# Start-up of the norm gains and parameter table: first gain on its own path, remaining rows loaded by the Pool queue and transposed after the first product, activation table preloaded

A Trainium2 kernel in raw Bass, reviewed for correctness before it was run.

## The reference

~~~python
import jax, jax.numpy as jnp
from jax import lax
import numpy as np
D_MODEL = 2048
BATCH = 1
SEQ = 256
DEPTH = 1
CHUNK = 64
N_MEM = 256
RMS_EPS = 1e-6
RW_HEADS = 16
RW_HEAD_DIM = 64
RW_WIDTH = RW_HEADS * RW_HEAD_DIM
RW_DECAY_LORA = 64
RW_AAA_LORA = 64
RW_GATE_LORA = 160
RW_GN_EPS = 64e-5
RW_COLS = 3 * RW_WIDTH + RW_DECAY_LORA + RW_AAA_LORA + RW_GATE_LORA
GDN_QK_HEADS = 4
GDN_V_HEADS = 8
GDN_HEAD_DIM = 128
GDN_QK_WIDTH = GDN_QK_HEADS * GDN_HEAD_DIM
GDN_V_WIDTH = GDN_V_HEADS * GDN_HEAD_DIM
GDN_CONV = 4
GDN_CONV_CH = 2 * GDN_QK_WIDTH + GDN_V_WIDTH
GDN_COLS = GDN_CONV_CH + GDN_V_WIDTH + 2 * GDN_V_HEADS
N_BRANCH = 2
BRANCH_WIDTH = 1024
GATE_COLS = N_BRANCH * D_MODEL
IN_COLS = RW_COLS + GDN_COLS + GATE_COLS
MEM_HEADS = 4
MEM_HEAD_DIM = D_MODEL // MEM_HEADS
D_FF = 5632
kernel_name = "rwkv7_gdn_macaron_hybrid"
def _split(t, sizes):
    return jnp.split(t, [int(s) for s in np.cumsum(sizes)[:-1]], axis=-1)
def _rmsnorm(x, g, eps=RMS_EPS):
    xf = x.astype(jnp.float32)
    y = xf * lax.rsqrt(jnp.mean(xf * xf, axis=-1, keepdims=True) + eps)
    return (y * g.astype(jnp.float32)).astype(x.dtype)
def _l2norm(x, eps=1e-6):
    xf = x.astype(jnp.float32)
    return xf * lax.rsqrt(jnp.sum(xf * xf, axis=-1, keepdims=True) + eps)
def _swiglu_ffn(x, norm_g, w_gate, w_up, w_down):
    h = _rmsnorm(x, norm_g)
    return (jax.nn.silu(h @ w_gate) * (h @ w_up)) @ w_down
def _token_shift(x):
    return jnp.pad(x, ((0, 0), (1, 0), (0, 0)))[:, :-1]
def _causal_depthwise_conv(x, w):
    K, C = w.shape
    return lax.conv_general_dilated(
        x, w[:, None, :], window_strides=(1,), padding=[(K - 1, 0)],
        dimension_numbers=("NWC", "WIO", "NWC"), feature_group_count=C)
def _rwkv7_recurrence(r, w, k, v, a, b):
    B_, T, H, N = r.shape
    def step(S, inp):
        r_t, w_t, k_t, v_t, a_t, b_t = inp
        sa = jnp.einsum("bhij,bhj->bhi", S, a_t)
        S = S * w_t[:, :, None, :] + sa[..., None] * b_t[:, :, None, :] + v_t[..., None] * k_t[:, :, None, :]
        return S, jnp.einsum("bhij,bhj->bhi", S, r_t)
    xs = tuple(jnp.moveaxis(t, 1, 0) for t in (r, w, k, v, a, b))
    _, y = lax.scan(step, jnp.zeros((B_, H, N, N), jnp.float32), xs)
    return jnp.moveaxis(y, 0, 1)
def _rwkv7_branch(cols, shift_mu, w0, w2, a0, a2, g2, k_k, k_a, r_k, ln_w, ln_b):
    B_, T, _ = cols.shape
    cols = cols + (_token_shift(cols) - cols) * shift_mu
    r, k, v, wl, al, gl = _split(cols, (RW_WIDTH, RW_WIDTH, RW_WIDTH, RW_DECAY_LORA, RW_AAA_LORA, RW_GATE_LORA))
    w_log = -jax.nn.softplus(-(w0 + jnp.tanh(wl) @ w2)) - 0.5
    a = jax.nn.sigmoid(a0 + al @ a2)
    g = jax.nn.sigmoid(gl) @ g2
    def heads(t):
        return t.reshape(B_, T, RW_HEADS, RW_HEAD_DIM).astype(jnp.float32)
    kk = _l2norm(heads(k * k_k))
    k = k * (1 + (a - 1) * k_a)
    r_h, k_h, v_h, a_h = heads(r), heads(k), heads(v), heads(a)
    decay = jnp.exp(-jnp.exp(heads(w_log)))
    y = _rwkv7_recurrence(r_h, decay, k_h, v_h, -kk, kk * a_h)
    mu = jnp.mean(y, axis=-1, keepdims=True)
    var = jnp.mean(jnp.square(y - mu), axis=-1, keepdims=True)
    y = ((y - mu) * lax.rsqrt(var + RW_GN_EPS)).reshape(B_, T, RW_WIDTH)
    y = y * ln_w.astype(jnp.float32) + ln_b.astype(jnp.float32)
    bonus = jnp.sum(r_h * k_h * r_k.astype(jnp.float32), axis=-1, keepdims=True) * v_h
    y = y + bonus.reshape(B_, T, RW_WIDTH)
    return (y * g.astype(jnp.float32)).astype(cols.dtype)
def _chunked_gated_delta_rule(q, k, v, g, beta):
    B_, T, H, Dk = q.shape
    Dv = v.shape[-1]
    nc = T // CHUNK
    def to_chunks(t):
        return t.reshape((B_, nc, CHUNK, H) + t.shape[3:]).swapaxes(2, 3)
    q, k, v, g, beta = map(to_chunks, (q, k, v, g, beta))
    gc = jnp.cumsum(g, axis=-1)
    idx = jnp.arange(CHUNK)
    lower = idx[:, None] >= idx[None, :]
    strict = idx[:, None] > idx[None, :]
    diff = gc[..., :, None] - gc[..., None, :]
    decay = jnp.where(lower, jnp.exp(jnp.where(lower, diff, 0.0)), 0.0)
    k_beta = k * beta[..., None]
    v_beta = v * beta[..., None]
    m = jnp.where(strict, jnp.einsum("bnhid,bnhjd->bnhij", k_beta, k) * decay, 0.0)
    tri = m + jnp.eye(CHUNK, dtype=m.dtype)
    u = lax.linalg.triangular_solve(tri, v_beta, left_side=True, lower=True, unit_diagonal=True)
    w = lax.linalg.triangular_solve(tri, k_beta * jnp.exp(gc)[..., None], left_side=True, lower=True, unit_diagonal=True)
    a_qk = jnp.where(lower, jnp.einsum("bnhid,bnhjd->bnhij", q, k) * decay, 0.0)
    def step(S, inp):
        q_c, k_c, u_c, w_c, a_c, gc_c = inp
        v_new = u_c - jnp.einsum("bhld,bhde->bhle", w_c, S)
        o = (jnp.einsum("bhld,bhde->bhle", q_c * jnp.exp(gc_c)[..., None], S)
             + jnp.einsum("bhij,bhje->bhie", a_c, v_new))
        g_last = gc_c[..., -1]
        S = (S * jnp.exp(g_last)[..., None, None]
             + jnp.einsum("bhld,bhle->bhde", k_c * jnp.exp(g_last[..., None] - gc_c)[..., None], v_new))
        return S, o
    xs = tuple(jnp.moveaxis(t, 1, 0) for t in (q, k, u, w, a_qk, gc))
    _, o = lax.scan(step, jnp.zeros((B_, H, Dk, Dv), jnp.float32), xs)
    return o.transpose(1, 0, 3, 2, 4).reshape(B_, T, H, Dv)
def _gdn_branch(cols, conv_w, a_log, dt_bias, norm_w):
    B_, T, _ = cols.shape
    qkv, z, b_raw, a_raw = _split(cols, (GDN_CONV_CH, GDN_V_WIDTH, GDN_V_HEADS, GDN_V_HEADS))
    qkv = jax.nn.silu(_causal_depthwise_conv(qkv.astype(jnp.float32), conv_w.astype(jnp.float32)))
    q, k, v = _split(qkv, (GDN_QK_WIDTH, GDN_QK_WIDTH, GDN_V_WIDTH))
    rep = GDN_V_HEADS // GDN_QK_HEADS
    q = jnp.repeat(_l2norm(q.reshape(B_, T, GDN_QK_HEADS, GDN_HEAD_DIM)), rep, axis=2) * (GDN_HEAD_DIM ** -0.5)
    k = jnp.repeat(_l2norm(k.reshape(B_, T, GDN_QK_HEADS, GDN_HEAD_DIM)), rep, axis=2)
    v = v.reshape(B_, T, GDN_V_HEADS, GDN_HEAD_DIM)
    beta = jax.nn.sigmoid(b_raw.astype(jnp.float32))
    g = -jnp.exp(a_log.astype(jnp.float32)) * jax.nn.softplus(a_raw.astype(jnp.float32) + dt_bias.astype(jnp.float32))
    o = _chunked_gated_delta_rule(q, k, v, g, beta)
    z = z.reshape(B_, T, GDN_V_HEADS, GDN_HEAD_DIM).astype(jnp.float32)
    o = o * lax.rsqrt(jnp.mean(o * o, axis=-1, keepdims=True) + RMS_EPS) * norm_w.astype(jnp.float32) * jax.nn.silu(z)
    return o.reshape(B_, T, GDN_V_WIDTH).astype(cols.dtype)
def _memory_cross_attention(h, mem, q_norm, kv_norm, w_mq, w_mk, w_mv, w_mo):
    B_, T, _ = h.shape
    hq = _rmsnorm(h, q_norm)
    mkv = _rmsnorm(mem, kv_norm)
    q = (hq @ w_mq).reshape(B_, T, MEM_HEADS, MEM_HEAD_DIM)
    k = (mkv @ w_mk).reshape(B_, -1, MEM_HEADS, MEM_HEAD_DIM)
    v = (mkv @ w_mv).reshape(B_, -1, MEM_HEADS, MEM_HEAD_DIM)
    s = jnp.einsum("bthd,bmhd->bhtm", q, k).astype(jnp.float32) * (MEM_HEAD_DIM ** -0.5)
    p = jax.nn.softmax(s, axis=-1).astype(v.dtype)
    o = jnp.einsum("bhtm,bmhd->bthd", p, v).reshape(B_, T, D_MODEL)
    return o @ w_mo
def setup_inputs(seed: int = 0) -> dict:
    key = jax.random.key(seed)
    ks = iter(jax.random.split(key, 48))
    L = DEPTH
    def nrm(shape, scale):
        return jax.random.normal(next(ks), shape, jnp.float32) * scale
    def gain(shape):
        return 1.0 + nrm(shape, 0.02)
    def unif(shape, lo, hi):
        return jax.random.uniform(next(ks), shape, jnp.float32, lo, hi)
    dt = jnp.exp(unif((L, GDN_V_HEADS), float(np.log(1e-3)), float(np.log(1e-1))))
    return {
        "x": nrm((BATCH, SEQ, D_MODEL), 1.0),
        "mem": nrm((BATCH, N_MEM, D_MODEL), 1.0),
        "ffn1_norm": gain((L, D_MODEL)),
        "ffn1_w_gate": nrm((L, D_MODEL, D_FF), D_MODEL ** -0.5),
        "ffn1_w_up": nrm((L, D_MODEL, D_FF), D_MODEL ** -0.5),
        "ffn1_w_down": nrm((L, D_FF, D_MODEL), D_FF ** -0.5),
        "mix_norm": gain((L, D_MODEL)),
        "w_in": nrm((L, D_MODEL, IN_COLS), D_MODEL ** -0.5),
        "rw_shift_mu": unif((L, RW_COLS), 0.0, 1.0),
        "rw_w0": unif((L, RW_WIDTH), -6.0, -1.0),
        "rw_w2": nrm((L, RW_DECAY_LORA, RW_WIDTH), 0.1 * RW_DECAY_LORA ** -0.5),
        "rw_a0": nrm((L, RW_WIDTH), 0.1),
        "rw_a2": nrm((L, RW_AAA_LORA, RW_WIDTH), 0.1 * RW_AAA_LORA ** -0.5),
        "rw_g2": nrm((L, RW_GATE_LORA, RW_WIDTH), RW_GATE_LORA ** -0.5),
        "rw_k_k": 0.85 + nrm((L, RW_WIDTH), 0.02),
        "rw_k_a": 1.0 + nrm((L, RW_WIDTH), 0.02),
        "rw_r_k": nrm((L, RW_HEADS, RW_HEAD_DIM), 0.1),
        "rw_ln_w": gain((L, RW_WIDTH)),
        "rw_ln_b": nrm((L, RW_WIDTH), 0.01),
        "gdn_conv_w": nrm((L, GDN_CONV, GDN_CONV_CH), GDN_CONV ** -0.5),
        "gdn_a_log": jnp.log(unif((L, GDN_V_HEADS), 1.0, 16.0)),
        "gdn_dt_bias": dt + jnp.log(-jnp.expm1(-dt)),
        "gdn_norm_w": gain((L, GDN_HEAD_DIM)),
        "w_lift": nrm((L, N_BRANCH, BRANCH_WIDTH, D_MODEL), BRANCH_WIDTH ** -0.5),
        "w_out": nrm((L, D_MODEL, D_MODEL), D_MODEL ** -0.5),
        "mem_q_norm": gain((L, D_MODEL)),
        "mem_kv_norm": gain((L, D_MODEL)),
        "w_mq": nrm((L, D_MODEL, D_MODEL), D_MODEL ** -0.5),
        "w_mk": nrm((L, D_MODEL, D_MODEL), D_MODEL ** -0.5),
        "w_mv": nrm((L, D_MODEL, D_MODEL), D_MODEL ** -0.5),
        "w_mo": nrm((L, D_MODEL, D_MODEL), D_MODEL ** -0.5),
        "ffn2_norm": gain((L, D_MODEL)),
        "ffn2_w_gate": nrm((L, D_MODEL, D_FF), D_MODEL ** -0.5),
        "ffn2_w_up": nrm((L, D_MODEL, D_FF), D_MODEL ** -0.5),
        "ffn2_w_down": nrm((L, D_FF, D_MODEL), D_FF ** -0.5),
        "final_norm": gain((D_MODEL,)),
    }
def reference(x, mem, ffn1_norm, ffn1_w_gate, ffn1_w_up, ffn1_w_down,
              mix_norm, w_in, rw_shift_mu, rw_w0, rw_w2, rw_a0, rw_a2, rw_g2,
              rw_k_k, rw_k_a, rw_r_k, rw_ln_w, rw_ln_b,
              gdn_conv_w, gdn_a_log, gdn_dt_bias, gdn_norm_w,
              w_lift, w_out,
              mem_q_norm, mem_kv_norm, w_mq, w_mk, w_mv, w_mo,
              ffn2_norm, ffn2_w_gate, ffn2_w_up, ffn2_w_down, final_norm):
    B_, T, _ = x.shape
    h = x
    for l in range(DEPTH):
        h = h + 0.5 * _swiglu_ffn(h, ffn1_norm[l], ffn1_w_gate[l], ffn1_w_up[l], ffn1_w_down[l])
        u = _rmsnorm(h, mix_norm[l])
        proj = u @ w_in[l]
        rw_cols, gdn_cols, gate_cols = _split(proj, (RW_COLS, GDN_COLS, GATE_COLS))
        y_rw = _rwkv7_branch(rw_cols, rw_shift_mu[l], rw_w0[l], rw_w2[l], rw_a0[l], rw_a2[l], rw_g2[l],
                             rw_k_k[l], rw_k_a[l], rw_r_k[l], rw_ln_w[l], rw_ln_b[l])
        y_gdn = _gdn_branch(gdn_cols, gdn_conv_w[l], gdn_a_log[l], gdn_dt_bias[l], gdn_norm_w[l])
        gates = jax.nn.sigmoid(gate_cols.reshape(B_, T, N_BRANCH, D_MODEL))
        merged = (gates[:, :, 0] * (y_rw @ w_lift[l, 0])
                  + gates[:, :, 1] * (y_gdn @ w_lift[l, 1]))
        h = h + merged @ w_out[l]
        h = h + _memory_cross_attention(h, mem, mem_q_norm[l], mem_kv_norm[l], w_mq[l], w_mk[l], w_mv[l], w_mo[l])
        h = h + 0.5 * _swiglu_ffn(h, ffn2_norm[l], ffn2_w_gate[l], ffn2_w_up[l], ffn2_w_down[l])
    return _rmsnorm(h, final_norm)
_drawn_inputs = setup_inputs
def setup_inputs(seed=0):
    import zlib
    import numpy as np
    out = dict(_drawn_inputs(seed))
    spreads = {}
    factors = {'ffn1_norm': 6.025,
     'mix_norm': 3.916,
     'rw_w2': 42.349,
     'rw_a0': 4.67,
     'rw_a2': 4.778,
     'rw_k_k': 200.0,
     'rw_k_a': 8.0,
     'rw_ln_w': 200.0,
     'rw_ln_b': 200.0,
     'gdn_norm_w': 36.435,
     'mem_q_norm': 8.0,
     'mem_kv_norm': 23.552,
     'ffn2_norm': 34.488,
     'final_norm': 24.489}
    for name, (base, spread) in spreads.items():
        noise = np.random.default_rng([zlib.crc32(name.encode()), seed]).standard_normal(out[name].shape)
        drawn = base * np.exp(spread * noise) if base else spread * noise
        out[name] = __import__('jax').numpy.asarray(drawn.astype(out[name].dtype))
    for name, factor in factors.items():
        out[name] = (out[name] * factor).astype(out[name].dtype)
    return out
~~~

## The kernel before

This version passed the check below.

Parts that the change does not touch are left out, as marked.

~~~python
from contextlib import ExitStack
import concourse.bass as bass
from concourse import mybir
F32 = mybir.dt.float32
F32R = mybir.dt.float32r
ALU = mybir.AluOpType
ACT = mybir.ActivationFunctionType
AX_X = mybir.AxisListType.X
ds = bass.ds
P = 128
T = 256
TT = T // P
D = 2048
KT = D // P
F = 5632
FT = F // P
CW = 512
SK = 2
RING = 4
NFC = F // CW
NDC = D // CW
RMS_EPS = 1e-6
C = 64
NCH = T // C
RW = 1024
RH = 64
RW_GN_EPS = 64e-5
LORA_D, LORA_A, LORA_G = 64, 64, 160
LORA = LORA_D + LORA_A + LORA_G
RW_COLS = 3 * RW + LORA
GH = 128
GHV = 8
GQ = 512
GV = 1024
CONV = 4
# ... lines 36 to 39 left out
AUXW = LORA + 2 * GHV
MH = 4
MHD = D // MH
MHK = MHD // P
HALVES = 2
EXP_HALF = 0.6065306597126334
PRM_LIST = [("ffn1_norm", KT), ("mix_norm", KT), ("mem_q_norm", KT), ("mem_kv_norm", KT), ("ffn2_norm", KT),
# ... lines 47 to 49 left out
PRM = {}
# ... lines 51 to 57 left out
NPRM = _at
STEPS = {
# ... lines 60 to 78 left out
SLOTS_ACT = {
# ... lines 80 to 93 left out
SLOTS_DVE = {
# ... lines 95 to 163 left out
def build(nc, A):
    prods, turns, nats = plan()
    with ExitStack() as ctx:
        sems = {}
        def sem(name):
            if name not in sems:
                sems[name] = ctx.enter_context(nc.semaphore(name))
            return sems[name]
        base = -(-nc.sbuf_base // 64) * 64
        ctx.enter_context(nc.sbuf_tensor("slab", [P, 207 * 256], F32))
        def at(name, kib, shape, dt=F32):
            return nc.alloc_sbuf_tensor_at(name, [P] + shape, dt, offset=int(base + kib * 1024))
        h = at("h", 0, [TT, D])
        raw = at("raw", 16, [RING, SK, CW])
# ... lines 178 to 180 left out
        xlo = at("xlo", 80, [KT, T], F32R)
        ident = at("ident", 96, [P])
        ones = at("ones", 96.5, [P])
        headones = at("headones", 97, [P])
# ... lines 185 to 189 left out
        eye2 = at("eye2", 104.75, [C])
        prm = at("prm", 98.75, [NPRM])
        scanmask = at("scanmask", 99.75, [T])
        gr = at("gr", 100.75, [4, T])
        AR = 105
        hhi = at("hhi", AR, [FT, T], F32R)
        hlo = at("hlo", AR + 44, [FT, T], F32R)
        nat = at("nat", 193, [TT, CW])
        gs = at("gs", 197, [TT, CW])
        xf = at("xf", 201, [4, T])
        ss = at("ss", 205, [TT, NDC])
        ssum = at("ssum", 205.0625, [TT])
        rms = at("rms", 205.125, [TT])
        rstd = at("rstd", 205.1875, [TT])
        epsn = at("epsn", 205.25, [1])
        scal = at("scal", 205.5, [16 * 24])
        pp = ctx.enter_context(nc.psum_tensor("pp", [P, 4, CW], F32))
        pa = ctx.enter_context(nc.psum_tensor("pa", [P, 4, T], F32))
        pb = ctx.enter_context(nc.psum_tensor("pb", [P, 4, T], F32))
        def pair(par):
            return pp[:, 2 * par:2 * par + 2, :]
        LOADED = [sem(f"loaded{s}") for s in range(RING)]
        whi_ready, wlo_ready, slot_used = sem("whi_ready"), sem("wlo_ready"), sem("slot_used")
        nat_ready, turned, xf_ready = sem("nat_ready"), sem("turned"), sem("xf_ready")
        hi_ready, x_ready = sem("hi_ready"), sem("x_ready")
        sumsq_ready, ms_ready, rms_ready = sem("sumsq_ready"), sem("ms_ready"), sem("rms_ready")
        X_LOADED = [sem(f"x_loaded{c}") for c in range(NDC)]
        PRM_LOADED = [sem(f"prm_loaded{g}") for g in range(2)]
        prm_clear = sem("prm_clear")
        rstd_ready, ident_ready = sem("rstd_ready"), sem("ident_ready")
        consts_ready, prm_turned, prm_ready = sem("consts_ready"), sem("prm_turned"), sem("prm_ready")
        stored = sem("stored")
        two_pieces = [prods[k][0]["slot"] for k in ("aux", "gdn0", "gdn1")]
        def slot_of(base_slot, j, i=0):
            n = base_slot + j
            twice = sum(min(max((n - first) // RING + 1, 0), 2) for first in two_pieces)
            return n % RING, n + 16 * i, 16 * (n // RING + 1 + twice) + 64 * i
        def wait_pair(eng, need):
            if need is not None:
                eng.wait_ge(sem(need[0]), need[1])
        def load_slot(sp, src, base_slot, j, i=0, width=CW):
            s, n, _ = slot_of(base_slot, j, i)
            if not (isinstance(n, int) and n < RING):
                sp.wait_ge(wlo_ready, n - RING + 1)
            dst = raw[:, s, :, :] if width == CW else raw[:, s, :, 0:width]
            sp.dma_start(dst, src).then_inc(LOADED[s], 16)
        def split_hi(act, base_slot, j, i=0, width=CW):
# ... lines 237 to 241 left out
        def split_lo(dve, base_slot, j, i=0, width=CW):
            s, n, _ = slot_of(base_slot, j, i)
            dve.wait_ge(whi_ready, n + 1)
            nc.vector.tensor_tensor(wlo[:, s, :, 0:width], raw[:, s, :, 0:width],
                                    whi[:, s, :, 0:width].bitcast(F32), ALU.subtract).then_inc(wlo_ready, 1)
        def multiply(pe, pr, free, acts, i=0, width=CW, k0=0, ahead_of=()):
# ... lines 248 to 253 left out
        def multiply_normed(pe, pr, free, tag, live, ahead, width=CW):
            t, s = turns[tag]
            for c in range(NDC - len(live), min(ahead, NDC)):
                turn_h(pe, t + c, c, live[c - NDC])
            wait_pair(pe, free)
# ... lines 259 to 281 left out
        BG = [pr for phase in ("gdn1", "rw0", "rw1", "gates") for pr in prods[phase]]
        BGN = len(BG) * (KT // SK)
# ... lines 284 to 330 left out
        def take(dve, t, s, gain=None):
# ... lines 332 to 335 left out
            if gain is None:
                nc.vector.tensor_copy(xf[:, :, :], pa[:, :, :]).then_inc(xf_ready, 1)
            else:
                for kk in range(4):
# ... lines 340 to 344 left out
        def x_lo(dve, s, dst_hi, dst_lo):
            dve.wait_ge(hi_ready, s + 1)
            nc.vector.tensor_tensor(dst_lo, xf[:, :, :], dst_hi.bitcast(F32), ALU.subtract).then_inc(x_ready, 1)
        def sumsq(act, src, q, c):
            if NDC * q + c > 0:
# ... lines 350 to 354 left out
        def norm_root(act, q):
            act.wait_ge(ms_ready, q + 1)
            nc.scalar.activation(rms[:, :], ssum[:, :], ACT.Sqrt, bias=epsn[:, 0:1], scale=1.0 / D).then_inc(rms_ready, 1)
        def norm_sum(dve, q):
            dve.wait_ge(sumsq_ready, NDC * (q + 1))
            nc.vector.tensor_reduce(ssum[:, :], ss[:, :, :], AX_X, ALU.add).then_inc(ms_ready, 1)
        def norm_recip(dve, q):
            dve.wait_ge(rms_ready, q + 1)
            nc.vector.reciprocal(rstd[:, :], rms[:, :]).then_inc(rstd_ready, 1)
            dve.wait_ge(rstd_ready, q + 1)
        def norm_scale(dve, q):
            norm_sum(dve, q)
            norm_recip(dve, q)
        def norm_chunk(dve, src, c, t):
            if t > 0:
                dve.wait_ge(turned, t)
            for tt in range(TT):
                op = nc.vector.tensor_scalar(nat[:, tt, :], src[:, tt, c * CW:(c + 1) * CW], rstd[:, tt:tt + 1], None, ALU.mult)
            op.then_inc(nat_ready, 1)
        EARLY = RING + 2
        def x_take(dve, tag, gain, c):
            t, s = turns[tag]
            take(dve, t + c, s + c, PRM[gain] + 4 * c)
        def x_low(dve, tag, c):
            x_lo(dve, turns[tag][1] + c, xhi[:, 4 * c:4 * c + 4, :], xlo[:, 4 * c:4 * c + 4, :])
# ... lines 380 to 402 left out
        def scaled_silu(act, dst, par):
            for tt in range(TT):
                op = nc.scalar.activation(dst[:, tt, :], pp[:, 2 * par + tt, :], ACT.Silu, scale=rstd[:, tt:tt + 1])
            return op
        def scaled_take(dve, dst, par, width=CW):
            for tt in range(TT):
                op = nc.vector.tensor_scalar(dst[:, tt, 0:width], pp[:, 2 * par + tt, 0:width], rstd[:, tt:tt + 1], None, ALU.mult)
            return op
        chain = {}
        def link(eng, ins):
# ... lines 413 to 415 left out
            eng.wait_ge(sem(name), chain[name])
        dve_engine, act_engine, pool_engine = type(nc.vector), type(nc.scalar), type(nc.gpsimd)
        def x_load(sp, c):
            cols = slice(c * CW, (c + 1) * CW)
            sp.dma_start(h[:, :, cols], A["x"][0].rearrange("(t p) d -> p t d", p=P)[:, :, cols]).then_inc(X_LOADED[c], 16)
        def ffn_load(sp, tag, w_gate, w_up, w_down):
            gu, dn = prods[tag + "gu"], prods[tag + "dn"]
# ... lines 423 to 428 left out
                        src = w[j * SK * P:(j + 1) * SK * P, ds(i * CW, CW)].rearrange("(k p) n -> p k n", p=P)
                        load_slot(sp, src, gu[m]["slot"], j, i)
            chunk(0, ((0, 0), (2, 1), (4, 2), (4, 3)) if tag == "f1" else ())
            with sp.Fori(1, NFC) as i:
                chunk(i)
            for c in range(NDC):
                for j in range(FT // SK):
                    src = w_down[j * SK * P:(j + 1) * SK * P, c * CW:(c + 1) * CW].rearrange("(k p) n -> p k n", p=P)
                    load_slot(sp, src, dn[c]["slot"], j)
        def ready_of(pr):
            return sem(pr["released"][0]), pr["released"][1]
        def ffn_pe(pe, tag, then=None):
            gu, dn = prods[tag + "gu"], prods[tag + "dn"]
            t0, s0 = turns[tag + "act"]
            n0 = nats[tag + "act"]
            if tag == "f1":
                live = [(X_LOADED[c], 16) for c in range(NDC)]
                multiply_normed(pe, gu[0], gu[0]["free"], "f1norm", live, 1)
                prm_turn(pe, 1)
            else:
                multiply_normed(pe, gu[0], gu[0]["free"], "f2norm", [ready_of(prods["mo"][3])], 2)
            multiply(pe, gu[1], gu[1]["free"], (xhi, xlo))
            with pe.Fori(1, NFC) as i:
                multiply(pe, gu[0], (gu[0]["released"][0], gu[0]["released"][1] + i - 1), (xhi, xlo), i)
                turn(pe, t0 + i - 1, n0 + i - 1)
                multiply(pe, gu[1], ("nat_ready", n0 + i), (xhi, xlo), i)
            pe.wait_ge(x_ready, s0 + NFC - 1)
            for c in range(NDC):
                late = ((RING, lambda: turn(pe, t0 + NFC - 1, n0 + NFC - 1)),
                        (FT // SK - 2, lambda: pe.wait_ge(x_ready, s0 + NFC))) if c == 0 else ()
                if c > 0 and then is not None:
                    late = ((6, lambda: turn_h(pe, turns[then][0] + c - 1, c - 1, ready_of(dn[c - 1]))),)
                multiply(pe, dn[c], dn[c]["free"], (hhi, hlo), ahead_of=late)
        def ffn_act(act, tag, then=None):
            gu, dn = prods[tag + "gu"], prods[tag + "dn"]
            t0, s0 = turns[tag + "act"]
            n0 = nats[tag + "act"]
            def chunk(i, first):
# ... lines 467 to 469 left out
                for j in range(KT // SK):
# ... lines 471 to 476 left out
                    if j == 4:
# ... lines 478 to 480 left out
                        act.wait_ge(nat_ready, n0 + i)
                        scaled_silu(act, gs, gu[0]["par"]).then_inc(sem(gu[0]["released"][0]), 1)
            chunk(0, True)
            with act.Fori(1, NFC) as i:
# ... lines 485 to 495 left out
        def ffn_dve(dve, tag, then=None, gain=None):
            gu, dn = prods[tag + "gu"], prods[tag + "dn"]
            t0, s0 = turns[tag + "act"]
            def gated(i):
                dve.wait_ge(slot_used, gu[1]["done"] + 16 * i)
                dve.wait_ge(sem(gu[0]["released"][0]), gu[0]["released"][1] + i)
                dve.wait_ge(turned, t0 + i)
                for tt in range(TT):
                    op = nc.vector.scalar_tensor_tensor(nat[:, tt, :], pp[:, 2 * gu[1]["par"] + tt, :], rstd[:, tt:tt + 1], gs[:, tt, :],
                                                        ALU.mult, ALU.mult)
                op.then_inc(nat_ready, 1)
            def chunk(i, first):
                if not first:
                    for j in range(KT // SK):
                        split_lo(dve, gu[0]["slot"], j, i)
                        if j == 4:
                            gated(i - 1)
                for j in range(KT // SK):
                    split_lo(dve, gu[1]["slot"], j, i)
                    if j == 1 and first and tag == "f1":
                        prm_take(dve, 1)
                    if j == 2 and first and tag == "f1":
                        norm_sum(dve, 0)
                    if j == 3 and first and tag == "f1":
                        norm_recip(dve, 0)
                    if j == 2 and not first:
                        take(dve, t0 + i - 1, s0 + i - 1)
                    if j == 6 and not first:
                        x_lo(dve, s0 + i - 1, hhi[:, ds(4 * i - 4, 4), :], hlo[:, ds(4 * i - 4, 4), :])
            chunk(0, True)
            with dve.Fori(1, NFC) as i:
                chunk(i, False)
            for c in range(NDC):
                for j in range(FT // SK):
                    split_lo(dve, dn[c]["slot"], j)
                    if c == 0 and j == 3:
                        gated(NFC - 1)
                    if c == 0 and j == 6:
                        take(dve, t0 + NFC - 1, s0 + NFC - 1)
# ... lines 535 to 542 left out
        def residual(dve, pr, c, scale):
            dve.wait_ge(slot_used, pr["done"])
            hc = h[:, :, c * CW:(c + 1) * CW]
            nc.vector.scalar_tensor_tensor(hc, pair(pr["par"]), scale, hc, ALU.mult, ALU.add).then_inc(sem(pr["released"][0]), 1)
        auxt = at("auxt", AR, [3, T + 1])
        lora = at("lora", AR + 3.25, [3, T])
# ... lines 549 to 636 left out
        proj = nc.dram_tensor("proj", (17, T, CW), F32, kind="Internal").ap()
        row_dram = nc.dram_tensor("row_dram", (2, GHV, T), F32, kind="Internal").ap()
        y_turned = nc.dram_tensor("y_turned", (16, P, T), F32, kind="Internal").ap()
# ... lines 640 to 646 left out
        INV_MM, INV_DVE, INV_ACT = 11, 6, 5
# ... lines 648 to 779 left out
        AUX = prods["aux"][0]
        BEFORE_AUX = 3
# ... lines 782 to 807 left out
        def aux_dve(dve):
# ... lines 809 to 818 left out
            dve.wait_ge(sem("aux_turned"), 1)
            dve.wait_ge(sem("gdn_loaded"), 32)
            v_.tensor_copy(beta_t[0:GHV, :], pa[0:GHV, 3, :]).then_inc(sem("beta_raw"), 1)
            link(dve, v_.tensor_scalar(sp_a[0:GHV, :], pb[0:GHV, 0, :], dtb, None, ALU.add))
            link(dve, v_.tensor_scalar(gc_t[0:GHV, :], sp_a[0:GHV, :], -1.0, None, ALU.mult))
            v_.tensor_tensor(sp_b[0:GHV, :], sp_a[0:GHV, :], gc_t[0:GHV, :], ALU.max).then_inc(sem("abs_ready"), 1)
            v_.tensor_copy(auxt[:, 0:2, 1:T + 1], pa[:, 0:2, :])
            link(dve, v_.tensor_copy(auxt[0:32, 2, 1:T + 1], pa[0:32, 2, :]))
# ... lines 827 to 840 left out
        def scalars_dve(dve):
            dve.wait_ge(sem("scalars_turned"), 1)
            nc.vector.tensor_copy(scal[:, 0:32], pb[:, 2, 0:32]).then_inc(sem("scalars_ready"), 1)
        def aux_act(act):
            first = prods["gdn0"][0]["slot"]
# ... lines 846 to 850 left out
            split_hi(act, first, 7)
            act.wait_ge(sem("gdn_loaded"), 32)
            link(act, nc.scalar.activation(nal, nal, ACT.Exp))
            act.wait_ge(sem("abs_ready"), 1)
# ... lines 855 to 947 left out
        def gdn_act(act, hf):
# ... lines 949 to 971 left out
            if hf > 0:
                bg("z")
                act.wait_ge(sem("z_loaded"), 16)
                nc.scalar.activation(zg[:, :, :], zg[:, :, :], ACT.Silu).then_inc(sem("z_act"), 1)
            bg("conv")
            act.wait_ge(sem("g_conv"), 2 * hf + 1)
# ... lines 978 to 980 left out
            act.wait_ge(sem("g_conv"), 2 * n)
            nc.scalar.activation(vg[:, :, :], vg[:, :, :], ACT.Silu).then_inc(sem("g_vact"), 1)
            bg("ln")
            act.wait_ge(sem("g_norms"), n)
# ... lines 985 to 1016 left out
        def gdn_dve(dve, hf):
# ... lines 1018 to 1063 left out
            link(dve, op)
            v_.tensor_scalar(dec[:, :, :], dec[:, :, :], 0.0, None, ALU.min).then_inc(sem("g_diff"), 1)
            bg("norms")
            dve.wait_ge(sem("g_conv"), 2 * n)
# ... lines 1068 to 1146 left out
            if hf > 0:
                dve.wait_ge(sem("y_stored"), 16 * hf)
            v_.tensor_scalar(xf[:, :, :], pa[:, :, :], prm[:, PRM["gdn_norm"]:PRM["gdn_norm"] + 1], None, ALU.mult).then_inc(sem("y_ready"), 1)
            bg("y")
            dve.wait_ge(sem("y_ready"), n)
# ... lines 1152 to 1361 left out
        def rw_dve(dve, hf):
# ... lines 1363 to 1466 left out
            dve.wait_ge(sem("r_centsq"), n)
            v_.tensor_reduce(msum[:, :], gs[:, :, :].rearrange("p t (h c) -> p (t h) c", c=RH), AX_X, ALU.add).then_inc(sem("r_var"), 1)
            bg("std")
            dve.wait_ge(sem("r_std"), n)
# ... lines 1471 to 1498 left out
        def lift_pe(pe):
            L = prods["lift"]
# ... lines 1501 to 1517 left out
        def lift_act(act):
            L = prods["lift"]
# ... lines 1520 to 1543 left out
        def y_lo(dve, n, src, tiles):
            dve.wait_ge(sem("y_hi"), n)
            nc.vector.tensor_tensor(ylo[:, tiles, :], src, yhi[:, tiles, :].bitcast(F32), ALU.subtract).then_inc(sem("y_split"), 1)
        def lift_dve(dve):
            L = prods["lift"]
# ... lines 1549 to 1588 left out
        def attn_pe(pe):
            O, KV, Q, MO = prods["out"], prods["mkv"], prods["mq"], prods["mo"]
# ... lines 1591 to 1655 left out
        def attn_act(act):
            O, KV, Q, MO = prods["out"], prods["mkv"], prods["mq"], prods["mo"]
# ... lines 1658 to 1713 left out
        def attn_dve(dve):
            O, KV, Q, MO = prods["out"], prods["mkv"], prods["mq"], prods["mo"]
# ... lines 1716 to 1747 left out
            for c in range(2 * NDC):
                for j in range(RING if c == 0 else 0, KT // SK):
# ... lines 1750 to 1760 left out
                    if j == 1 and c > NDC + 1:
                        take(dve, tq + c - NDC - 2, sq + c - NDC - 2, PRM["mem_q_norm"] + 4 * (c - NDC - 2))
                if c > NDC + 1:
                    e = c - NDC - 2
# ... lines 1765 to 1767 left out
            v_nat(NDC - 1)
            take(dve, tq + 2, sq + 2, PRM["mem_q_norm"] + 8)
            norm_chunk(dve, h, 3, tq + 3)
            x_lo(dve, sq + 2, qhi[:, 8:12, :], qlo[:, 8:12, :])
            for j in range(RING, EARLY):
                split_lo(dve, Q[0]["slot"], j)
            take(dve, tq + 3, sq + 3, PRM["mem_q_norm"] + 12)
            x_lo(dve, sq + 3, qhi[:, 12:16, :], qlo[:, 12:16, :])
            def q_nat(c):
# ... lines 1777 to 1805 left out
            for g in range(MH + 1):
                if g < MH:
                    dve.wait_ge(sem("p_scores"), g + 1)
                    link(dve, v_.tensor_reduce(mx[:, g, :], bank[2 + g % 2], AX_X, ALU.max))
                    v_.tensor_scalar(nmx[:, g, :], mx[:, g, :], -MHD ** -0.5, None, ALU.mult).then_inc(sem("p_max"), 1)
                    dve.wait_ge(sem("p_exp"), g + 1)
# ... lines 1812 to 1828 left out
                        residual(dve, MO[c - 1], c - 1, 1.0)
                    if c > 0 and j == 6:
                        x_take(dve, "f2norm", "ffn2_norm", c - 1)
                    if c > 0 and j == 7:
                        x_low(dve, "f2norm", c - 1)
        fgain = at("fgain", 64, [D])
        def next_hi(act, phase):
            for j in range(RING):
                split_hi(act, prods[phase][0]["slot"], j)
        def next_lo(dve, phase):
            for j in range(RING):
                split_lo(dve, prods[phase][0]["slot"], j)
        def store_y(sp, tile, n):
            sp.wait_ge(sem("y_ready"), n)
            sp.dma_start(y_turned[tile:tile + 4].rearrange("k p t -> p k t"), xf[:, :, :]).then_inc(sem("y_stored"), 16)
        def last_sumsq(act, pr, q):
            act.wait_ge(sem(pr["released"][0]), pr["released"][1])
            sumsq(act, h, q, NDC - 1)
        def prm_turn(pe, g):
            pe.wait_ge(PRM_LOADED[g], 16 * sum(r // P == g for r in PRM.values()))
            nc.tensor.transpose(pb[:, 0, g * P:(g + 1) * P], nat[:, g, 0:P], ident[:, :]).then_inc(prm_turned, 1)
        def prm_take(dve, g):
            dve.wait_ge(prm_turned, g + 1)
            cols = slice(g * P, min((g + 1) * P, NPRM))
            nc.vector.tensor_copy(prm[:, cols], pb[:, 0, cols]).then_inc(prm_ready, 1)
            dve.wait_ge(prm_ready, g + 1)
        block = ctx.enter_context(nc.Block())
        @block.gpsimd
        def _(pool):
            g = nc.gpsimd
            g.memset(nat[:, :, :], 0.0).then_inc(prm_clear, 1)
            pool.wait_ge(prm_clear, 1)
            link(pool, g.memset(epsn[:, :], RMS_EPS))
            link(pool, g.memset(ident[:, :], 0.0))
            g.affine_select(out=ident[:, :], in_=ident[:, :], compare_op=ALU.not_equal, fill=1.0, base=0,
                            pattern=[[-1, P]], channel_multiplier=1).then_inc(ident_ready, 1)
            pool.wait_ge(ident_ready, 1)
            link(pool, g.memset(ones[:, :], 1.0))
            link(pool, g.memset(headones[:, :], 0.0))
            link(pool, g.memset(eye[:, :], 0.0))
            for c in range(2):
                rows = slice(c * C, (c + 1) * C)
                link(pool, g.memset(headones[rows, rows], 1.0))
                link(pool, g.affine_select(out=eye[rows, :], in_=eye[rows, :], compare_op=ALU.not_equal, fill=1.0, base=0,
                                           pattern=[[-1, C]], channel_multiplier=1))
                for mask, op, pattern in ((m_inc, ALU.is_ge, [[1, C]]), (m_up, ALU.is_gt, [[1, C]]),
                                          (m_upo, ALU.is_gt, [[16, C // 16], [0, 16]])):
                    link(pool, g.affine_select(out=mask[rows, :], in_=ones[rows, 0:C], compare_op=op, fill=0.0, base=0,
                                               pattern=pattern, channel_multiplier=-1))
            link(pool, g.tensor_tensor(m_upd[:, :], m_up[:, :], m_upo[:, :], ALU.subtract))
            link(pool, g.tensor_tensor(eye2[:, :], eye[:, :], eye[:, :], ALU.add))
            link(pool, g.memset(scanmask[:, :], 1.0))
            g.memset(scanmask[:, :].rearrange("p (c t) -> p c t", t=C)[:, :, 0:1], 0.0).then_inc(consts_ready, 1)
            def fetch_rows(hf, *free):
                for name, value in free:
                    pool.wait_ge(sem(name), value)
                for m, (dst, loaded) in enumerate(((gr, "gr_loaded"), (bb, "bb_loaded"))):
                    src = row_dram[m, 4 * hf:4 * hf + 4].rearrange("(o h) t -> o h t", o=1).to_broadcast([P, 4, T])
                    g.dma_start(dst[:, :, :], src).then_inc(sem(loaded), 16)
            pool.wait_ge(sem("beta_ready"), 1)
            g.dma_start(row_dram[1], beta_t[0:GHV, :]).then_inc(sem("rows_stored"), 16)
            pool.wait_ge(sem("gc_ready"), 1)
            g.dma_start(row_dram[0], gc_t[0:GHV, :]).then_inc(sem("rows_stored"), 16)
            pool.wait_ge(sem("rows_stored"), 32)
            fetch_rows(0)
            def fetch(q, dst, loaded, *free):
                pool.wait_ge(sem("spooled"), 16 * (q + 1))
                for name, value in free:
                    pool.wait_ge(sem(name), value)
                g.dma_start(dst[:, :, :], proj[q].rearrange("(t p) c -> p t c", p=P)).then_inc(sem(loaded), 16)
            fetch(0, gs, "gs_loaded")
            fetch_rows(1, ("g_kb", 1), ("g_eg", 1))
            fetch(1, vnat, "vnat_loaded", ("g_mats", 1))
            fetch(2, zg, "z_loaded", ("g_out", 1))
            store_y(pool, 8, 1)
            fetch(3, gs, "gs_loaded", ("mix_turned", 3))
            for hf in range(HALVES):
                cols = slice(hf * CW, (hf + 1) * CW)
                if hf == 0:
                    pool.wait_ge(sem("g_eg"), HALVES)
                    pool.wait_ge(sem("inv_dve0"), INV_DVE * HALVES)
                else:
                    pool.wait_ge(sem("inv_dve0"), INV_DVE * (HALVES + 1))
                    pool.wait_ge(sem("inv_dve1"), INV_DVE)
                g.dma_start(wa2[0:LORA_D, :], A["rw_w2"][0][:, cols]).then_inc(sem("lora_loaded"), 16)
                g.dma_start(wa2[LORA_D:P, :], A["rw_a2"][0][:, cols]).then_inc(sem("lora_loaded"), 16)
                g.dma_start(g2a[:, :], A["rw_g2"][0][0:P, cols]).then_inc(sem("lora_loaded"), 16)
                g.dma_start(g2b[0:32, :], A["rw_g2"][0][P:LORA_G, cols]).then_inc(sem("lora_loaded"), 16)
                fetch(4 + 3 * hf, nat, "nat_loaded", ("g_out_turned", HALVES) if hf == 0 else ("r_out_turned", 1))
                store_y(pool, 12 if hf == 0 else 0, HALVES + hf)
                fetch(5 + 3 * hf, gs, "gs_loaded", ("mix_turned", 5 + 3 * hf))
                if hf == 0:
                    fetch(6, gs, "gs_loaded", ("r_var", 1))
            pool.wait_ge(sem("r_y"), NCH * HALVES)
            pool.wait_ge(sem("r_state"), (NCH + 1) * HALVES)
            pool.wait_ge(sem("y_stored"), 16 * (HALVES + 1))
            for tiles, loaded in ((slice(8, 16), "deltanet_loaded"), (slice(0, 4), "rwkv_loaded")):
                g.dma_start(yf[:, tiles, :], y_turned[tiles].rearrange("k p t -> p k t")).then_inc(sem(loaded), 16)
            for c in range(NDC):
# ... lines 1928 to 1930 left out
                fetch(9 + NDC + c, gates_of[c % 2][1], gate_loaded("b", c), free)
            pool.wait_ge(slot_used, prods["f2dn"][0]["slot"])
            g.dma_start(fgain[:, :], A["final_norm"].rearrange("(m d) -> m d", m=1).to_broadcast([P, D])).then_inc(sem("fgain_loaded"), 16)
        @block.sync
        def _(sp):
            ffn_load(sp, "f1", A["ffn1_w_gate"][0], A["ffn1_w_up"][0], A["ffn1_w_down"][0])
            def weights(w, cols, pr, rows0=0):
                for j in range(pr["ns"]):
                    rows = slice(rows0 + j * SK * P, rows0 + (j + 1) * SK * P)
                    load_slot(sp, w[rows, cols].rearrange("(k p) n -> p k n", p=P), pr["slot"], j)
            w_in = A["w_in"][0]
            for j in range(KT // SK):
# ... lines 1943 to 1963 left out
                for m in range(2):
                    weights(A["w_lift"][0, 1 - m], slice(c * CW, (c + 1) * CW), prods["lift"][2 * c + m])
                if c == 0:
                    sp.wait_ge(sem("y_split"), 2)
                    for tt in range(TT):
                        sp.dma_start(msb[:, tt, :], A["mem"][0, tt * P:(tt + 1) * P, :]).then_inc(sem("mem_loaded"), 16)
            for phase, ws in (("out", ("w_out",)), ("mkv", ("w_mk", "w_mv")), ("mq", ("w_mq",)), ("mo", ("w_mo",))):
                for m, w in enumerate(ws):
                    for c in range(NDC):
                        weights(A[w][0], slice(c * CW, (c + 1) * CW), prods[phase][NDC * m + c])
            ffn_load(sp, "f2", A["ffn2_w_gate"][0], A["ffn2_w_up"][0], A["ffn2_w_down"][0])
            for c in range(NDC):
                sp.wait_ge(sem("out_ready"), c + 1)
                sp.dma_start(A["out"][0].rearrange("(t p) d -> p t d", p=P)[:, :, c * CW:(c + 1) * CW],
                             h[:, :, c * CW:(c + 1) * CW]).then_inc(stored, 16)
            sp.wait_ge(stored, 16 * NDC)
        @block.scalar
        def _(act):
            act.wait_ge(prm_clear, 1)
            for g in range(2):
                for name, src, m in prm_sources(A):
                    r = PRM[name]
                    if r // P == g:
                        act.dma_start(nat[r % P:r % P + m, g, 0:src.shape[-1]], src).then_inc(PRM_LOADED[g], 16)
            for cell, name in ((dtb, "gdn_dt_bias"), (nal, "gdn_a_log")):
                act.dma_start(cell, A[name][0].rearrange("(g m) -> g m", m=1)).then_inc(sem("gdn_loaded"), 16)
            first = prods["f1gu"][0]["slot"]
            split_hi(act, first, 0)
            x_high(act, "f1norm", 0)
            split_hi(act, first, 1)
            split_hi(act, first, 2)
            x_high(act, "f1norm", 1)
            split_hi(act, first, 3)
            split_hi(act, first, 4)
            x_high(act, "f1norm", 2)
            split_hi(act, first, 5)
            x_high(act, "f1norm", 3)
            split_hi(act, first, 6)
            sumsq(act, h, 0, 0)
            split_hi(act, first, 7)
            sumsq(act, h, 0, 1)
            ffn_act(act, "f1", "mixnorm")
            for j in range(RING):
                split_hi(act, AUX["slot"], j, width=AUXW)
            last_sumsq(act, prods["f1dn"][3], 1)
            norm_act(act, 1, "mixnorm", AUX, AUXW)
            next_hi(act, "gdn0")
            aux_act(act)
            for hf in range(HALVES):
                gdn_act(act, hf)
            for hf in range(HALVES):
                rw_act(act, hf)
            lift_act(act)
            attn_act(act)
            next_hi(act, "f2gu")
            last_sumsq(act, prods["mo"][3], 4)
            norm_act(act, 4, "f2norm", prods["f2gu"][0])
            ffn_act(act, "f2")
            last_sumsq(act, prods["f2dn"][3], 5)
            norm_root(act, 5)
        @block.vector
        def _(dve):
            prm_take(dve, 0)
            first = prods["f1gu"][0]["slot"]
            for c in range(NDC):
                x_take(dve, "f1norm", "ffn1_norm", c)
                split_lo(dve, first, 2 * c)
                x_low(dve, "f1norm", c)
                split_lo(dve, first, 2 * c + 1)
            ffn_dve(dve, "f1", "mixnorm", "mix_norm")
            for j in range(RING):
                split_lo(dve, AUX["slot"], j, width=AUXW)
            residual(dve, prods["f1dn"][3], 3, 0.5)
            norm_dve(dve, 1, "mixnorm", "mix_norm", AUX, AUXW)
            next_lo(dve, "gdn0")
            aux_dve(dve)
            for hf in range(HALVES):
                gdn_dve(dve, hf)
            for hf in range(HALVES):
                rw_dve(dve, hf)
            lift_dve(dve)
            attn_dve(dve)
            next_lo(dve, "f2gu")
            residual(dve, prods["mo"][3], 3, 1.0)
            norm_dve(dve, 4, "f2norm", "ffn2_norm", prods["f2gu"][0])
            ffn_dve(dve, "f2")
            residual(dve, prods["f2dn"][3], 3, 0.5)
            norm_scale(dve, 5)
            dve.wait_ge(sem("fgain_loaded"), 16)
            for c in range(NDC):
                cols = slice(c * CW, (c + 1) * CW)
                for tt in range(TT):
                    op = nc.vector.scalar_tensor_tensor(h[:, tt, cols], h[:, tt, cols], rstd[:, tt:tt + 1], fgain[:, cols], ALU.mult, ALU.mult)
                op.then_inc(sem("out_ready"), 1)
        @block.tensor
        def _(pe):
            pe.wait_ge(ident_ready, 1)
            prm_turn(pe, 0)
            ffn_pe(pe, "f1", "mixnorm")
            aux_pe(pe)
            for hf in range(HALVES):
                gdn_pe(pe, hf)
            for hf in range(HALVES):
                rw_pe(pe, hf)
            lift_pe(pe)
            attn_pe(pe)
            ffn_pe(pe, "f2")
def prm_sources(A):
    def rows(v):
        return v.rearrange("(m p) -> m p", p=P)
    mu = A["rw_shift_mu"][0]
    wide = 3 * RW
    out = [("ffn1_norm", rows(A["ffn1_norm"][0]), KT), ("mix_norm", rows(A["mix_norm"][0]), KT),
           ("mem_q_norm", rows(A["mem_q_norm"][0]), KT), ("mem_kv_norm", rows(A["mem_kv_norm"][0]), KT),
           ("ffn2_norm", rows(A["ffn2_norm"][0]), KT), ("mu_rkv", rows(mu[0:wide]), wide // P),
           ("mu_wa", rows(mu[wide:wide + P]), 1), ("mu_g0", rows(mu[wide + P:wide + 2 * P]), 1),
# ... lines 2080 to 2086 left out
_INS = ['x', 'mem', 'ffn1_norm', 'ffn1_w_gate', 'ffn1_w_up', 'ffn1_w_down', 'mix_norm', 'w_in', 'rw_shift_mu', 'rw_w0',
        'rw_w2', 'rw_a0', 'rw_a2', 'rw_g2', 'rw_k_k', 'rw_k_a', 'rw_r_k', 'rw_ln_w', 'rw_ln_b', 'gdn_conv_w',
        'gdn_a_log', 'gdn_dt_bias', 'gdn_norm_w', 'w_lift', 'w_out', 'mem_q_norm', 'mem_kv_norm', 'w_mq', 'w_mk',
        'w_mv', 'w_mo', 'ffn2_norm', 'ffn2_w_gate', 'ffn2_w_up', 'ffn2_w_down', 'final_norm']
def kernel(**inputs):
# ... lines 2092 to 2096 left out
    for name in _INS:
        a = np.ascontiguousarray(inputs[name])
        arrays[f"in_{name}"] = a
        aps[name] = nc.dram_tensor(f"in_{name}", a.shape, mybir.dt.from_np(a.dtype), kind="ExternalInput").ap()
    aps["out"] = nc.dram_tensor("out", (1, T, D), F32, kind="ExternalOutput").ap()
# ... lines 2102 to 2105 left out
~~~

## The change

The change shortens the path to the first FFN product. Only the `ffn1_norm` gain is needed at once, so its 16 rows go by one ScalarE-queue DMA into `gs`, through a small transpose into `pb[:, 2, 0:KT]`, and into `prm[:, 0:KT]`. All other parameter rows move to the Pool queue behind a smaller clear of `nat`, and both 128-row groups are transposed and copied after the first gate product. Pool now builds the identity first, and ScalarE preloads the Silu table while it would otherwise wait.

~~~diff
--- before.py
+++ after.py
@@ -214,9 +214,8 @@
         hi_ready, x_ready = sem("hi_ready"), sem("x_ready")
         sumsq_ready, ms_ready, rms_ready = sem("sumsq_ready"), sem("ms_ready"), sem("rms_ready")
         X_LOADED = [sem(f"x_loaded{c}") for c in range(NDC)]
         PRM_LOADED = [sem(f"prm_loaded{g}") for g in range(2)]
-        prm_clear = sem("prm_clear")
         rstd_ready, ident_ready = sem("rstd_ready"), sem("ident_ready")
         consts_ready, prm_turned, prm_ready = sem("consts_ready"), sem("prm_turned"), sem("prm_ready")
         stored = sem("stored")
         two_pieces = [prods[k][0]["slot"] for k in ("aux", "gdn0", "gdn1")]
@@ -443,8 +442,9 @@
             n0 = nats[tag + "act"]
             if tag == "f1":
                 live = [(X_LOADED[c], 16) for c in range(NDC)]
                 multiply_normed(pe, gu[0], gu[0]["free"], "f1norm", live, 1)
+                prm_turn(pe, 0)
                 prm_turn(pe, 1)
             else:
                 multiply_normed(pe, gu[0], gu[0]["free"], "f2norm", [ready_of(prods["mo"][3])], 2)
             multiply(pe, gu[1], gu[1]["free"], (xhi, xlo))
@@ -512,8 +512,9 @@
                             gated(i - 1)
                 for j in range(KT // SK):
                     split_lo(dve, gu[1]["slot"], j, i)
                     if j == 1 and first and tag == "f1":
+                        prm_take(dve, 0)
                         prm_take(dve, 1)
                     if j == 2 and first and tag == "f1":
                         norm_sum(dve, 0)
                     if j == 3 and first and tag == "f1":
@@ -1843,27 +1844,40 @@
             sp.dma_start(y_turned[tile:tile + 4].rearrange("k p t -> p k t"), xf[:, :, :]).then_inc(sem("y_stored"), 16)
         def last_sumsq(act, pr, q):
             act.wait_ge(sem(pr["released"][0]), pr["released"][1])
             sumsq(act, h, q, NDC - 1)
+        def gain_turn(pe):
+            pe.wait_ge(sem("gain_loaded"), 16)
+            nc.tensor.transpose(pb[:, 2, 0:KT], gs[0:KT, 0, 0:P], ident[0:KT, 0:KT]).then_inc(prm_turned, 1)
+        def gain_take(dve):
+            dve.wait_ge(prm_turned, 1)
+            nc.vector.tensor_copy(prm[:, 0:KT], pb[:, 2, 0:KT]).then_inc(prm_ready, 1)
+            dve.wait_ge(prm_ready, 1)
         def prm_turn(pe, g):
-            pe.wait_ge(PRM_LOADED[g], 16 * sum(r // P == g for r in PRM.values()))
+            pe.wait_ge(PRM_LOADED[g], 16 * sum(r // P == g for r in PRM.values() if r > 0))
             nc.tensor.transpose(pb[:, 0, g * P:(g + 1) * P], nat[:, g, 0:P], ident[:, :]).then_inc(prm_turned, 1)
         def prm_take(dve, g):
-            dve.wait_ge(prm_turned, g + 1)
-            cols = slice(g * P, min((g + 1) * P, NPRM))
+            dve.wait_ge(prm_turned, g + 2)
+            cols = slice(max(g * P, KT), min((g + 1) * P, NPRM))
             nc.vector.tensor_copy(prm[:, cols], pb[:, 0, cols]).then_inc(prm_ready, 1)
-            dve.wait_ge(prm_ready, g + 1)
+            dve.wait_ge(prm_ready, g + 2)
         block = ctx.enter_context(nc.Block())
         @block.gpsimd
         def _(pool):
             g = nc.gpsimd
-            g.memset(nat[:, :, :], 0.0).then_inc(prm_clear, 1)
-            pool.wait_ge(prm_clear, 1)
-            link(pool, g.memset(epsn[:, :], RMS_EPS))
             link(pool, g.memset(ident[:, :], 0.0))
             g.affine_select(out=ident[:, :], in_=ident[:, :], compare_op=ALU.not_equal, fill=1.0, base=0,
                             pattern=[[-1, P]], channel_multiplier=1).then_inc(ident_ready, 1)
             pool.wait_ge(ident_ready, 1)
+            link(pool, g.memset(nat[:, :, 0:P], 0.0))
+            link(pool, g.memset(epsn[:, :], RMS_EPS))
+            for half in range(2):
+                for name, src, m in prm_sources(A):
+                    r = PRM[name]
+                    if r // P == half and r > 0:
+                        g.dma_start(nat[r % P:r % P + m, half, 0:src.shape[-1]], src).then_inc(PRM_LOADED[half], 16)
+            for cell, name in ((dtb, "gdn_dt_bias"), (nal, "gdn_a_log")):
+                g.dma_start(cell, A[name][0].rearrange("(g m) -> g m", m=1)).then_inc(sem("gdn_loaded"), 16)
             link(pool, g.memset(ones[:, :], 1.0))
             link(pool, g.memset(headones[:, :], 0.0))
             link(pool, g.memset(eye[:, :], 0.0))
             for c in range(2):
@@ -1978,16 +1992,10 @@
                              h[:, :, c * CW:(c + 1) * CW]).then_inc(stored, 16)
             sp.wait_ge(stored, 16 * NDC)
         @block.scalar
         def _(act):
-            act.wait_ge(prm_clear, 1)
-            for g in range(2):
-                for name, src, m in prm_sources(A):
-                    r = PRM[name]
-                    if r // P == g:
-                        act.dma_start(nat[r % P:r % P + m, g, 0:src.shape[-1]], src).then_inc(PRM_LOADED[g], 16)
-            for cell, name in ((dtb, "gdn_dt_bias"), (nal, "gdn_a_log")):
-                act.dma_start(cell, A[name][0].rearrange("(g m) -> g m", m=1)).then_inc(sem("gdn_loaded"), 16)
+            act.dma_start(gs[0:KT, 0, 0:P], A["ffn1_norm"][0].rearrange("(m p) -> m p", p=P)).then_inc(sem("gain_loaded"), 16)
+            nc.scalar.preload_act_table(ACT.Silu)
             first = prods["f1gu"][0]["slot"]
             split_hi(act, first, 0)
             x_high(act, "f1norm", 0)
             split_hi(act, first, 1)
@@ -2022,9 +2030,9 @@
             last_sumsq(act, prods["f2dn"][3], 5)
             norm_root(act, 5)
         @block.vector
         def _(dve):
-            prm_take(dve, 0)
+            gain_take(dve)
             first = prods["f1gu"][0]["slot"]
             for c in range(NDC):
                 x_take(dve, "f1norm", "ffn1_norm", c)
                 split_lo(dve, first, 2 * c)
@@ -2057,9 +2065,9 @@
                 op.then_inc(sem("out_ready"), 1)
         @block.tensor
         def _(pe):
             pe.wait_ge(ident_ready, 1)
-            prm_turn(pe, 0)
+            gain_turn(pe)
             ffn_pe(pe, "f1", "mixnorm")
             aux_pe(pe)
             for hf in range(HALVES):
                 gdn_pe(pe, hf)
~~~

## The check

The check is the build for the chip, then a run in the instruction-level simulator with its race detector on. The run must end, and the outputs must be finite and agree with the reference within bounds. The ways it can end:

A. it passes
B. a data race: two accesses to the same memory (SBUF, PSUM or DRAM) that nothing orders, a PSUM bank conflict among them
C. a semaphore race: a wait that different increments can meet, or an increment or clear that is not ordered with a wait and can change what the wait sees
D. deadlock or hang: instructions wait on each other for ever, whether the build finds the cycle, the simulator stops, or the run times out
E. NaN or inf turns up in an output or on the way
F. wrong values: finite, but they differ from the reference by more than the check allows
G. a read of memory that was never written or still holds another tile's data, or an access out of bounds
H. the build refuses the kernel: no space, an operand or instruction that the hardware rules do not allow, or a check of the builder such as low-precision accumulation
I. the chip stops the program with an error

## The review, before the run

**`pb` bank 0, the two deferred groups (least trust).** `pb` is `[P, 4, T]` in F32, so each index of the second axis is 1 KiB and `pb[:, 0:2, :]` is one 2 KiB bank. `pp` takes 8 KiB and `pa` 4 KiB, so `pb` is bank-aligned. `prm_turn(pe, 0)` writes `pb[:, 0, 0:128]` and `prm_turn(pe, 1)` writes `pb[:, 0, 128:256]`. Both fall in the same bank, on all partitions.

PE now issues the two back to back. Between them stands only `pe.wait_ge(PRM_LOADED[1], ...)`, which concerns DMAs into `nat`.

On VectorE, `prm_take(dve, 0)` waits for `prm_turned` at `g + 2` = 2, the first of the two transposes. It then reads `pb[:, 0, 16:128]`. No wait makes the second transpose follow that copy, and the copy does not wait for count 3. So a PE write and a VectorE read of one bank are unordered.

In the old code, group 0 was taken before any x chunk. PE reached `prm_turn(pe, 1)` only after products that needed VectorE's `x_ready`, so the order was implied. Moving `prm_turn(pe, 0)` removed that.

The columns are disjoint, so no value is overwritten. The Trainium skill (PSUM — Partial Sum Buffer) says two engines on one bank and quadrant collide even at disjoint columns, and asks for ordering by bank.

The timing is tight too. If the converted-weight ring has the same four slots, VectorE can reach j == 1 of `gu[1]` (slot 9) once slot 5 is consumed. PE still has slots 6 and 7 to multiply. VectorE would then be parked on count 2 and start its copy just as the second transpose runs. Having `prm_take(0)` wait for 3, or putting group 1 in another bank, would close this.

**`prm_turned` / `prm_ready` counts.** The increments are gain 1, group 0 2, group 1 3. The waits are 1, 2, 3. PE and VectorE each work in order. Safe as counts.

**`PRM_LOADED`.** The Pool loop and the wait both exclude `r > 0` failures, which drops only `ffn1_norm` at row 0. The totals match.

**`nat`.** The clear of `nat[:, :, 0:P]` is linked before the Pool DMAs. Transposes read only columns 0:P, so nothing unwritten is read. Rows 0:16 of group 0 stay zero and are skipped by `max(g * P, KT)`. `gated(0)` writes `nat` after `prm_take(1)` in VectorE order, hence after both transposes.

**`gs`.** `gain_loaded` at 16 orders the DMA before the transpose. ScalarE's Silu write to `gs` follows PE's first product. Any `sumsq` scratch use follows `x_high`, which follows VectorE's take and therefore `gain_turn`. Safe.

**`pb[:, 2, 0:KT]`.** It lies in the other `pb` bank and is read after count 1. Input `[16, 128]` with a 16×16 identity gives `[128, 16]`, all F32. Shapes agree.

**`epsn`.** It is now written after `ident_ready`. The order still holds: linked memset, Pool DMA, `PRM_LOADED`, PE, `prm_turned`, VectorE `norm_sum`, `ms_ready`, ScalarE `norm_root`.

**`gdn_loaded`.** Two Pool DMAs give 32, and the waits are for 32. Safe.

**Deadlock.** `prm_take(1)` already waited at this point for the end of the first product, so `prm_take(0)` adds no new cycle. Pool issues its DMAs without waiting on PE.

**Numerics.** The gain values are the same and only their route differs.

**Build.** `preload_act_table` is not seen elsewhere in the shown code, a small risk.

The remaining way to pass is a detector that compares byte ranges only.

A 29%, B 60%, C 2%, D 1%, E 1%, F 1%, G 1%, H 4%, I 1%.

Forecast: B.

## The result

The version failed with a data race.

~~~text
PsumBankConflict: PSUM bank conflict (core 0): DVE READ(pb) and the earlier PE WRITE(pb) both use PSUM bank 6, partitions 0-31, and nothing orders them: the earlier instruction is PE instruction #131 and engine DVE is only synchronized with PE instructions through #130. Two engines may not access one 2048-byte PSUM bank within the same 32-partition quadrant at the same time, reads included and whether or not their bytes overlap (here partitions 0-127 on PE and 0-127 on DVE): the bank is one single-ported RAM per partition and the hardware does not arbitrate. On trn2 the NEFF runs to completion and NRT reports TRAINIUM_NC_ERROR_TYPE_PSUM_COLLISION (NRT_EXEC_COMPLETED_WITH_ERR, code 1004), a colliding read can return corrupted data and a colliding Activation or DVE write is mostly dropped; measured for every pairing of a PE write, an Activation read or write and a DVE read or write in one block, clean across quadrants and across banks. Order the two with a semaphore wait, or put them on different banks. (neuron-cc's scheduler fences such pairs, in a pass concourse does not run; Tile serializes the accesses to each PSUM bank.)
Prior Instruction I-6979 :  PE Matmult wait:S[prm_loaded1]>=144 out=[dt.float32@pb_set+128:[[1024, 128], [1, 128]]] in=[dt.float32@ident_55_set:[[128, 128], [1, 128]], dt.float32@nat_69_set+512:[[1024, 128], [1, 128]]] start_tensor_calc=True stop_tensor_calc=True is_transpose=True tile_size=(128, 128) tile_position=(0, 0)  update:S[prm_turned]++1
Current Instruction I-4340 : DVE TensorCopy wait:S[prm_turned]>=2 out=[dt.float32@prm_64_set+16:[[249, 128], [1, 112]]] in=[dt.float32@pb_set+16:[[1024, 128], [1, 112]]]  update:S[prm_ready]++1
~~~

## The repair

A later version passed the same check. Against the failing version:

~~~diff
--- before.py
+++ after.py
@@ -1850,19 +1850,19 @@
             nc.tensor.transpose(pb[:, 2, 0:KT], gs[0:KT, 0, 0:P], ident[0:KT, 0:KT]).then_inc(prm_turned, 1)
         def gain_take(dve):
             dve.wait_ge(prm_turned, 1)
             nc.vector.tensor_copy(prm[:, 0:KT], pb[:, 2, 0:KT]).then_inc(prm_ready, 1)
             dve.wait_ge(prm_ready, 1)
         def prm_turn(pe, g):
             pe.wait_ge(PRM_LOADED[g], 16 * sum(r // P == g for r in PRM.values() if r > 0))
             nc.tensor.transpose(pb[:, 0, g * P:(g + 1) * P], nat[:, g, 0:P], ident[:, :]).then_inc(prm_turned, 1)
         def prm_take(dve, g):
-            dve.wait_ge(prm_turned, g + 2)
+            dve.wait_ge(prm_turned, 3)
             cols = slice(max(g * P, KT), min((g + 1) * P, NPRM))
             nc.vector.tensor_copy(prm[:, cols], pb[:, 0, cols]).then_inc(prm_ready, 1)
             dve.wait_ge(prm_ready, g + 2)
         block = ctx.enter_context(nc.Block())
         @block.gpsimd
         def _(pool):
             g = nc.gpsimd
             link(pool, g.memset(ident[:, :], 0.0))
             g.affine_select(out=ident[:, :], in_=ident[:, :], compare_op=ALU.not_equal, fill=1.0, base=0,
~~~

## Why

**The fault.** `pb` is `[P, 4, T]` in F32, so each index of its second axis takes 1 KiB and `pb[:, 0, :]` and `pb[:, 1, :]` share a 2 KiB bank. `pp` fills four banks and `pa` two, so that bank is number 6, the one in the message. `prm_turn` writes `pb[:, 0, g * P:(g + 1) * P]`: group 0 takes columns 0 to 127 and group 1 takes columns 128 to 255, both in bank 6 and on all 128 partitions.

After the change PE runs `prm_turn(pe, 0)` and then `prm_turn(pe, 1)`. Between the two transposes stands only `pe.wait_ge(PRM_LOADED[g], ...)`, which waits for DMAs into `nat` and says nothing of VectorE. `prm_turned` reads 1 after `gain_turn`, 2 after group 0 and 3 after group 1.

VectorE runs `prm_take(dve, 0)`, whose wait is `dve.wait_ge(prm_turned, g + 2)`, that is 2. It then reads `pb[:, 0, 16:128]`. When that wait passes, the group 1 transpose may not have started, may be running or may be done. No line makes PE wait for the copy before that transpose, and no line makes the copy wait for count 3.

**How the message arises.** The prior instruction writes `pb_set+128` from `nat_69_set+512` and waits for `prm_loaded1` at 144; it is the group 1 transpose, PE instruction #131. The current one copies 112 columns from `pb_set+16` to `prm_64_set+16` and waits for `prm_turned` at 2; it is the copy in `prm_take(dve, 0)`. A wait for 2 synchronizes VectorE with PE only as far as the group 0 transpose, which agrees with "only synchronized with PE instructions through #130". The column ranges are disjoint, but the rule goes by bank and quadrant.

In the version before, `prm_take(dve, 0)` was the first VectorE step, and `prm_turn(pe, 1)` came on PE only after `multiply_normed` for the first gate product. That product needs x chunks which VectorE prepares after the copy. The body of `multiply_normed` is only partly printed, but that version passed. Moving `prm_turn(pe, 0)` next to `prm_turn(pe, 1)` removed this implied order.

**The repair.** One line does it: `dve.wait_ge(prm_turned, g + 2)` becomes `dve.wait_ge(prm_turned, 3)`. `prm_turned` has three increments in the printed code, each attached to a transpose and the group 1 transpose the last of them, so it reads 3 once that transpose has completed. Both PE writes into bank 6 then precede both VectorE copies. For `g = 1` the old wait was already 3, so only the call with `g = 0` changes.

This is a cure and not a silencing: it adds a real wait between the two instructions. The columns copied and the counts of `prm_ready` (1, 2, 3) stay as they were. The diff has no other changed line. The group 0 copy now also waits for the group 1 loads, but the `prm_take(dve, 1)` that follows it had to wait for them anyway.

**Not settled.** The message states a missing order; it does not show that the two instructions overlapped in time. Putting group 1 in another bank should also remove the conflict (not run). No timing for either version is shown.

## On a chip

Yes, if the two instructions overlap in time: the Trainium skill (PSUM — Partial Sum Buffer) says that any two of TensorE, ScalarE and VectorE on one bank and quadrant at the same time raise `PSUM_COLLISION`, that the run ends with status 1004, and that a colliding read mostly returns wrong data, so parameter columns in `prm` could be corrupted. Whether they would overlap in a given run is not shown.

## The review in hindsight

The review was right in letter and in place. The deciding step was to turn the shape of `pb` into banks, see that both groups share one, and then set the wait value against the transposes: "It then reads `pb[:, 0, 16:128]`. No wait makes the second transpose follow that copy, and the copy does not wait for count 3." It also saw that the move of `prm_turn(pe, 0)` had removed an implied order, and it named the repair that was made.

One paragraph added little. "The timing is tight too" is put under a condition, a four-slot converted-weight ring; the printed `split_lo` agrees with it, since it indexes `whi` and `wlo` with the `s` of `slot_of`, which takes four values. The tool's report turns on the missing order and not on time, so that paragraph was not needed for the finding. The 29% for A leaned partly on "a detector that compares byte ranges only", which the message contradicts with "whether or not their bytes overlap".

## What to carry to other kernels

When producer steps are moved next to each other, recheck what ordered the second producer after the first consumer; the order may have come only from work that used to stand between them. For PSUM, work out the bank from the tensor's start, shape and dtype and order engines per bank and quadrant, even where the columns are disjoint. If several writes fill one bank back to back, make the first reader wait for the count after the last of them, or put later writes in another bank. Check too that the next write to a bank waits for its last reader.
